# A change to a kernel

A Trainium2 kernel in raw Bass. Each change is traced through the code before it is run; then its result is given, and at the end why.

## The inputs

From the reference program:

~~~python
D_MODEL = 1024
BATCH = 1
SEQ = 512
DEPTH = 1
N_MEM = 256
D_MIX = D_MODEL
D_A = D_MIX // 4
D_B = D_MIX // 4
D_C = D_MIX // 2
H_A = 4
H_B = 4
H_C = 4
DH_A = D_A // H_A
DH_B = D_B // H_B
DH_C = D_C // H_C
CHUNK = 128
CONV_B = 31
CONV_C = 4
CONV_F = 3
N_XHEADS = 4
DH_X = D_MODEL // N_XHEADS
D_FF = ((8 * D_MODEL // 3 + 255) // 256) * 256
D_IN = 2 * D_A + 2 * D_B + 2 * D_C + 2 * H_C
RMS_EPS = 1e-6
LN_EPS = 1e-5
DEPTH_2 = 2
NSA_HEADS = 8
NSA_KV_GROUPS = 2
NSA_HPG = NSA_HEADS // NSA_KV_GROUPS
NSA_HEAD_DIM = 64
NSA_WIDTH = NSA_HEADS * NSA_HEAD_DIM
NSA_KV_WIDTH = NSA_KV_GROUPS * NSA_HEAD_DIM
NSA_N_KV = 6
CMP_BLOCK = 32
CMP_STRIDE = 16
SEL_BLOCK = 64
SEL_TOP_N = 16
WINDOW = 512
NSA_QBLOCK = 64
POOL_WINDOWS = (2, 4, 8, 16)
POOL_GROUPS = len(POOL_WINDOWS)
POOL_WIDTH = D_MODEL - NSA_WIDTH
POOL_GROUP_DIM = POOL_WIDTH // POOL_GROUPS
A_IN = NSA_WIDTH + NSA_N_KV * NSA_KV_WIDTH + 3 * NSA_HEADS + POOL_WIDTH
GLA_HEADS = 4
GLA_KEY_WIDTH = D_MODEL // 2
def setup_inputs(seed=0):
    out = dict(first_inputs(seed))
    for name, value in second_inputs(seed + 1).items():
        if name != "x":
            out[name + "_2"] = value
    return out
def setup_inputs(seed=0):
    import zlib
    import numpy as np
    out = dict(_drawn_inputs(seed))
    spreads = {}
    factors = {'b_igate': 64.0,
     'ln_a_g': 8.0,
     'ln_a_b': 8.0,
     'conv_b_b': 4.263,
     'gn_b_g': 8.0,
     'gn_b_b': 8.0,
     'conv_c_b': 3.972,
     'hn_c_g': 7.498,
     'skip_c': 8.0,
     'norm_x_g': 8.0,
     'norm_mem_g': 8.0,
     'norm_ffn_g': 4.052,
     'conv_f_b': 5.231,
     'a_cmp_pos_2': 7.066,
     'a_cmp_b1_2': 39.956,
     'c_gate_b_2': 5.258}
    for name, (base, spread) in spreads.items():
        noise = np.random.default_rng([zlib.crc32(name.encode()), seed]).standard_normal(out[name].shape)
        drawn = base * np.exp(spread * noise) if base else spread * noise
        out[name] = __import__('jax').numpy.asarray(drawn.astype(out[name].dtype))
    for name, factor in factors.items():
        out[name] = (out[name] * factor).astype(out[name].dtype)
    return out
~~~

## The kernel

This version passes the check below. Parts that the changes do not touch are left out, as marked.

~~~python
from contextlib import ExitStack
import numpy as np
import concourse.bass as bass
from concourse import mybir
F32 = mybir.dt.float32
F32R = mybir.dt.float32r
BF16 = mybir.dt.bfloat16
ACT = mybir.ActivationFunctionType
ALU = mybir.AluOpType
AX = mybir.AxisListType
P = 128
D = 1024
S = 512
MEM = 256
KC = D // P
# ... lines 16 to 25 left out
N_CMP, CMP_BLOCK, CMP_STRIDE = 31, 32, 16
# ... lines 27 to 49 left out
def chunks_before(name):
    return KC * NORMS.index(name)
# ... lines 52 to 59 left out
CONSTS = [("ident", P), ("causal_T", P), ("causal_neg", P), ("avg64", P), ("ones", P),
# ... lines 61 to 64 left out
BATCHES = [(tb, br, c0, n) for tb, n in enumerate((4, 2, 1, 1)) for br in range(2) for c0 in range(0, 4, n)]
# ... lines 66 to 80 left out
def weight_stream(i):
# ... lines 82 to 84 left out
    def add(w, cols, k0=0, kc=KC):
        tiles.append(tile_of(w, k0, kc, cols))
    def add_wide(w, width):
        per = TILE // width
        for k0 in range(0, KC, per):
            tiles.append(w[k0 * P:(k0 + per) * P].reshape(per, P, width).transpose(1, 0, 2).reshape(P, TILE))
# ... lines 91 to 190 left out
def shape_constants():
# ... lines 192 to 196 left out
    return pack(CONSTS, {
        "ident": np.eye(P), "causal_T": np.where(r[:, None] <= r[None, :], 0.0, NEG),
        "causal_neg": np.where(r[None, :] <= r[:, None], 0.0, NEG),
        "avg64": avg64, "ones": np.ones((P, P)), "row_sel": row_sel.reshape(4, 4 * P),
# ... lines 201 to 228 left out
def memory_map(nc):
    m = {}
    at = 16512
    def place(name, shape, dtype, offset):
        m[name] = nc.alloc_sbuf_tensor_at(name, [P] + shape, dtype, offset=offset, align_bytes=4)[:]
    def region(nbytes):
        nonlocal at
        start = at
        at += nbytes
        return start
    def fill(start, table):
        for name, shape in table:
            place(name, shape, F32, start)
            start += 4 * int(np.prod(shape))
        return start
    ring = region(4 * RING * TILE)
    place("raw", [RING, TILE], F32, ring)
    place("w_hi", [RING, KC, P], F32R, region(4 * RING * TILE))
    place("w_lo", [RING, KC, P], F32R, region(4 * RING * TILE))
    place("h", [KC, S], F32, region(4 * KC * S))
    x = region(8 * KC * S)
    place("x_hi", [KC, S], F32R, x)
    place("x_lo", [KC, S], F32R, x + 4 * KC * S)
    y = region(8 * KC * S)
    place("y_hi", [KC, S], F32R, y)
    place("y_lo", [KC, S], F32R, y + 4 * KC * S)
    place("z", [RING, S], F32, region(4 * RING * S))
    place("const", [columns(CONSTS)[1]], F32, region(4 * columns(CONSTS)[1]))
    place("par", [columns(PARAMS)[1]], F32, region(4 * columns(PARAMS)[1] + 140))
    place("alpha_b", [32], F32, region(4 * 32))
# ... lines 259 to 272 stand in the diff
    assert e <= end, (e, end)
    place("ya_hi", [2, S], F32R, e - 4 * (TB * 256 + 2 * S + 2 * (CONV_B - 1) + TB * 6 + TB * 2 + 3 * TB + 2 * TB * 4))
    place("ya_lo", [2, S], F32R, e - 4 * (TB * 256 + TB * 6 + TB * 2 + 3 * TB + 2 * TB * 4))
    fill(x, [("q_c", [S]), ("k_c", [S]), ("v_c", [TB, P + 1]), ("w_c", [TB, S]), ("p_c", [TB, S]), ("cell_tok", [TB, P])])
    place("row_t", [S], F32, arena - 4 * 4 * S)
    place("row_F", [S], F32, arena - 4 * 3 * S)
    place("row_em", [S], F32, arena - 4 * 2 * S)
    place("row_M", [S], F32, arena - 4 * S)
    place("mn_hi", [KC, MEM], F32R, y)
    place("mn_lo", [KC, MEM], F32R, y + 4 * KC * MEM)
    place("y_mix", [KC, S], F32, y + 4 * KC * S)
    m["u_a"], m["conv_b"], m["oc_gate"] = m["y_mix"][:, 0:2], m["y_mix"][:, 2:4], m["y_mix"][:, 4:8]
    place("q_x", [KC, S], F32, a)
    e = fill(a + 4 * KC * S, [("xa_neg", [4]), ("xa_sum", [4])])
    assert e <= end
    m["p_x"] = m["z"].rearrange("p b n -> p (b n)").rearrange("p (i t n) -> p i t n", i=2, t=TB)
    place("pt_x", [2, 2, S], F32, arena - 4 * 6 * S)
    fill(arena, [("g_in", [2, S + CONV_F - 1]), ("g_act", [2, S])])
    e = fill(arena, [("k_pair", [2, 3, S // 2]), ("e_c", [2, 2, 8, 32]), ("hid_k", [2, 32]), ("hid_v", [2, 4, 32]),
# ... lines 292 to 296 left out
    place("vc", [2, 4, 64], F32, arena + 4 * (3 * S + 1024 + 448 + 2 * S + TB * 4 * 64 + 4 * S + 4 * (S + 16)))
    place("pool_s", [2, S + 16], F32, arena)
    fill(x, [("p_n", [3, 2, S]), ("pt_n", [2, 2, S])])
    m["pct"] = m["z"].rearrange("p b n -> p (b n)").rearrange("p (j n) -> p j n", n=P)
    place("w_cmp", [2, CMP_BLOCK // 2, 64], F32, y)
    place("a_hl", [S], F32R, arena)
    e = fill(arena, [("a_g", [S]), ("q_g", [4, S]), ("k_g", [4, S]), ("v_g", [TB, D]), ("gz", [S]), ("gt", [S]),
# ... lines 304 to 306 left out
    place("gate_hl", [S], F32R, y + 4 * KC * S)
    place("state", [2, 7, 256], F32, y + 4 * (KC + 1) * S)
    place("y_tok", [TB, 256], F32, arena - 4 * 2 * S)
    place("y_gla", [4, S], F32, arena - 4 * 6 * S)
    place("out_tok", [TB, D], F32, x)
    e = fill(arena + 4 * 6 * S, [("close_g", [D]), ("close_b", [D]), ("close_stats", [TB, 2, 6]), ("close_mv", [TB, 2]),
# ... lines 313 to 316 left out
class Program:
# ... lines 318 to 321 left out
        self.misc = ctx.enter_context(nc.psum_tensor("misc", [P, 4, 512], F32))[:]
# ... lines 323 to 325 left out
    def norm_banks(self, name, n=S):
        if name == "mem":
            return self.misc[:, 0, MEM:2 * MEM], self.misc[:, 0, 0:n], [self.misc[:, b, 0:n] for b in (3, 1, 2)]
        if name == "mix":
            return self.misc[:, 2], self.misc[:, 1], [self.misc[:, 3], self.misc[:, 1], self.misc[:, 0]]
        fourth = (START[BEFORE_STAGE[name]] + 3) % RING
        return self.misc[:, 2], self.misc[:, 1], [self.misc[:, 3], self.misc[:, 1], self.acc[:, fourth]]
# ... lines 333 to 338 left out
    def sem(self, name):
        if name not in self.sems:
            self.sems[name] = self.ctx.enter_context(self.nc.semaphore(name))
        return self.sems[name]
    def view(self, name):
        for tensor, where in self.tables:
            if name in where:
                at, n = where[name]
                return tensor[:, at:at + n]
        raise KeyError(name)
    def col(self, name, c, rows=P):
        return self.view(name)[0:rows, c:c + 1]
class Parts:
    def __init__(self, first, n, rest):
        self.first, self.n, self.rest = first, n, rest
    def __getitem__(self, at):
        rows, k = at
        return self.first[rows, k] if k < self.n else self.rest[rows, k]
# ... lines 357 to 359 left out
    def __init__(self, engine, sem, base=0):
        self.engine, self.sem, self.base, self.n = engine, sem, base, 0
    def mark(self, instruction):
        instruction.then_inc(self.sem, 1)
        self.n += 1
        return self.n
# ... lines 366 to 372 left out
def bf(ap):
    return ap.bitcast(F32)
def tensor_program(pr, pe):
    nc, m, acc, misc, sem = pr.nc, pr.m, pr.acc, pr.misc, pr.sem
    mm, turn = nc.tensor.matmul, nc.tensor.transpose
    ident, ones = pr.view("ident"), pr.view("ones")
# ... lines 379 to 394 left out
    def opening(t0, first_tile, norm):
        opening_of(t0, first_tile, x_hi, x_lo, "norm_high", "norm_ready", chunks_before(norm))
        if norm in KEPT:
            pe.wait_ge(sem("norm_kept"), KC * (KEPT.index(norm) + 1))
    def opening_of(t0, first_tile, hi, lo, high, ready, before, kc=KC, also=None, ready_before=None):
# ... lines 400 to 414 left out
    def pair_opening(t0, hi, lo, high, ready, before, alone, free, also=None):
# ... lines 416 to 439 left out
    def tokens(t0, width, hi, lo, blocks, ready=None, beside=None, banks=None):
        per = TILE // width
        tiles = KC // per
        for j in range(tiles):
            pe.wait_ge(sem("weights_split"), t0 + j + 1)
            w_hi, w_lo = (m[w][:, (t0 + j) % RING].rearrange("p k n -> p (k n)") for w in ("w_hi", "w_lo"))
            for b in range(blocks):
                per_bank = 512 // width
                first, final = b % per_bank == 0, b % per_bank == per_bank - 1
                if banks is None:
# ... lines 450 to 452 left out
                else:
                    out = banks[b // per_bank][:, blk(b % per_bank, width)]
# ... lines 455 to 465 left out
    def late_opening(t0, first_tile, norm):
        slots = [(first_tile + j) % RING for j in range(3)]
        before = chunks_before(norm)
        for j in range(3):
# ... lines 470 to 476 left out
            if j == 1:
                sum_squares(norm)
        pe.wait_ge(sem("norm_ready"), before + KC)
        for slot in slots:
            mm(acc[:, slot], m["w_hi"][:, slot, KC - 1], x_hi[:, KC - 1], start=False, stop=False)
            mm(acc[:, slot], m["w_hi"][:, slot, KC - 1], x_lo[:, KC - 1], start=False, stop=False)
            mm(acc[:, slot], m["w_lo"][:, slot, KC - 1], x_hi[:, KC - 1], start=False, stop=True).then_inc(sem("tile_done"), 1)
    def stage(name, hi, lo, n, at=0, norm=None):
        if norm in LATE:
            late_opening(START[name], START[name], norm)
        elif norm:
            opening(START[name], START[name], norm)
        for i in range(3 if norm else 0, n):
            t = START[name] + at + i
            dense(t, t % RING, hi, lo)
    def sum_squares(name, n=S):
        pe.wait_ge(sem("norm_added"), chunks_before(name) + KC)
        mm(pr.norm_banks(name, n)[1], ones, pr.square_sums(name)[:, 0:n], start=True, stop=True).then_inc(sem("norm_summed"), 1)
    def sum_features(name, part):
        i = LAYER_NORMS.index(name)
        pe.wait_ge(sem("ln_sum"), 2 * i + part + 1)
# ... lines 498 to 508 stand in the diff
            mm(acc[:, slot], ones, m["const"][:, 0:S], start=True, stop=True)
    def unnormed(k, slots):
        pe.wait_ge(sem("plain_high"), k + 1)
        for slot in slots:
            mm(acc[:, slot], m["w_hi"][:, slot, k], y_hi[:, k], start=k == 0, stop=False)
            mm(acc[:, slot], m["w_lo"][:, slot, k], y_hi[:, k], start=False, stop=False)
        pe.wait_ge(sem("plain_low"), k + 1)
        for slot in slots:
            last = mm(acc[:, slot], m["w_hi"][:, slot, k], y_lo[:, k], start=False, stop=k == KC - 1)
            if k == KC - 1:
                last.then_inc(sem("tile_done"), 1)
    pe.wait_ge(sem("warm"), 1)
    for _ in range(4):
        mm(acc[:, 3], m["sum_h"][:, 0:P], m["sum_h"], start=True, stop=True)
    pe.wait_ge(sem("first_half"), 1)
    for k in range(HALF):
        unnormed(k, (0,))
    claim(0)
# ... lines 527 to 532 left out
    for k in range(KC):
        if k == 3:
            pe.wait_ge(sem("const_in"), 16)
            sum_squares("mix")
        unnormed(k, (2,))
    def memory_norm(k):
        if k == 6:
            pe.wait_ge(sem("norm_rstd"), 1)
            sum_squares("mem", MEM)
# ... lines 542 to 544 left out
    pe.wait_ge(sem("xconv"), 4)
    pe.wait_ge(sem("rows"), 2)
    for sb in range(TB):
        turn(misc[:, 0, blk(sb, 4)], m["z"][0:4, 0, blk(sb)], ident[0:4, 0:4])
    pe.wait_ge(sem("rows"), 4)
# ... lines 550 to 553 left out
    ws = pr.view("wsT").rearrange("p (h t) -> p h t", h=4)
    b_s, half_sel = pr.view("b_s"), pr.view("half_sel")
    row_sel = pr.view("row_sel").rearrange("p (h n) -> p h n", h=4)
    wqkv = pr.view("wqkv").rearrange("p (x h e) -> p x h e", x=3, h=4)
# ... lines 558 to 566 left out
    def mem_v(j):
# ... lines 568 to 575 left out
        bank = pr.values_bank(j // 2)
        for b in range(MEM // P):
            out = bank[:, blk(b, 256)]
# ... lines 579 to 585 left out
    def conv_mean(c):
        pe.wait_ge(sem("tap%d" % c), CONV_B)
        mm(misc[:, c], pr.view("avg64"), m["conv_b"][:, c], start=True, stop=True).then_inc(sem("std_mean"), 1)
    def conv_var(c):
        pe.wait_ge(sem("std_sq"), c + 1)
        mm(misc[:, c], pr.view("avg64"), m["sq"][:, c], start=True, stop=True).then_inc(sem("std_var"), 1)
# ... lines 592 to 609 left out
        xconv = m["xconv"][:, head]
# ... lines 611 to 648 left out
    pe.wait_ge(sem("norm_ready"), chunks_before("mem") + KC)
# ... lines 650 to 711 left out
    def x_values(head):
        pe.wait_ge(sem("xa_pt"), 2 * head + 2)
        for e in range(2):
# ... lines 715 to 721 left out
            bank = misc[:, e] if head == 3 else acc[:, 2 + e]
            for mb in range(2):
                last = mm(bank, m["mem_v"][:, mb, blk(c)], m["pt_x"][:, head % 2, mb], start=mb == 0, stop=mb == 1)
# ... lines 725 to 751 left out
        t0, n, before = START["glu%d" % g], GLU_GROUPS[g], sum(GLU_GROUPS[:g])
# ... lines 753 to 763 left out
    def nsa_tile(j, after=None):
# ... lines 765 to 772 left out
    for j in range(CMP_BLOCK // 2):
        for i in range(2):
            pairs = m["k_pair"][:, i].rearrange("p g (n r) -> p g n r", r=CMP_STRIDE // 2)
            part, at = j // (CMP_STRIDE // 2), j % (CMP_STRIDE // 2)
            made = mm(misc[blk(i, 64), 0, 0:3 * N_CMP].rearrange("p (g n) -> p g n", g=3), m["w_cmp"][:, i, j],
                      pairs[:, :, part:part + N_CMP, at], start=j == 0, stop=j == CMP_BLOCK // 2 - 1)
# ... lines 779 to 787 left out
    cmp_w2, rows_k, rows_v = pr.view("cmp_w2"), blk(0, 64), blk(1, 64)
# ... lines 789 to 812 left out
    pool_w = pr.view("pool_w").rearrange("p (g n) -> p g n", g=4)
# ... lines 814 to 843 left out
    def n_values(b):
        tb, br, c0, heads = BATCHES[b]
        bank = misc[:, 2 + tb % 2]
        if br == 0 and c0 == 0:
# ... lines 848 to 851 left out
            for c in range(4):
                for g in range(2):
                    mm(bank[blk(g, 64), blk(c)], m["vc"][:, g, c], m["pct"][:, 2 * tb + g], start=c == 0, stop=False)
        pe.wait_ge(sem("n_pt"), b + 1)
        for sb in range(tb + 1):
            for g in range(2):
                pt = m["pt_n"][:, b % 2, g, 0:heads * (tb + 1) * P].rearrange("p (i s n) -> p i s n", i=heads, n=P)
                last = mm(bank[blk(g, 64), c0 * P:(c0 + heads) * P], m["v_br"][:, sb, 2 * br + g], pt[:, :, sb],
# ... lines 860 to 866 left out
    tokens(t0 + 13, 256, x_hi, x_lo, TB, beside=first_scores, banks=(misc[:, 0], misc[:, 3]))
# ... lines 868 to 935 left out
    def residual_turned(bank, b, half):
        for i in range(HALF):
            mm(bank[:, blk(i)], m["h"][:, HALF * half + i, blk(b)], ident, start=i == 0, stop=False, is_transpose=True)
    def closing(name, norm, high):
# ... lines 940 to 947 left out
        def products(bank, t, b, j):
            w_hi, w_lo = (m[w][:, t % RING].rearrange("p k n -> p (k n)") for w in ("w_hi", "w_lo"))
            for i in range(2):
                k = 2 * j + i
                mm(bank, y_hi[:, k, blk(b)], w_hi[:, blk(i, 512)], start=False, stop=False)
                mm(bank, y_hi[:, k, blk(b)], w_lo[:, blk(i, 512)], start=False, stop=False)
                last = mm(bank, y_lo[:, k, blk(b)], w_hi[:, blk(i, 512)], start=False, stop=k == KC - 1)
# ... lines 955 to 968 left out
        pe.sem_inc(sem("tile_done"), 1)
# ... lines 970 to 1026 left out
    def o_bank(head, tb):
        bank = misc[:, 2 + tb // 2] if head == 3 else acc[:, 2 + tb // 2]
        return bank[:, blk(tb % 2, 256)]
# ... lines 1030 to 1046 left out
    def gla_feature(head, e):
# ... lines 1048 to 1053 left out
        bank = misc[:, c // 7]
        for tb in range(TB):
            last = turn(bank[:, blk(tb)], m["y_tok"][:, tb, blk(e)], ident)
# ... lines 1057 to 1099 left out
def scalar_program(pr, act):
    nc, m, acc, misc, sem = pr.nc, pr.m, pr.acc, pr.misc, pr.sem
    f = nc.scalar.activation
    z = m["z"]
    own = Own(act, sem("act_step"))
    def out(t, slot, dst, func=ACT.Copy, src=None, **more):
        act.wait_ge(sem("tile_done"), t + 1)
        f(dst, acc[:, slot] if src is None else src, func, **more).then_inc(sem("tile_out"), 1)
    def out_wide(t, last, dst, func=ACT.Copy, src=None):
# ... lines 1109 to 1111 left out
        own.link(f(dst, src, ACT.Ln, bias=eps, scale=scale))
        f(dst, dst, ACT.Exp, scale=-0.5).then_inc(sem(name), 1)
    def square(name, k, src, n=S):
        if k >= 3:
            act.wait_ge(sem("norm_added"), chunks_before(name) + k - 1)
        dst = m["sq"][:, k % 2, 0:n] if k else pr.norm_banks(name, n)[0]
        f(dst, src[:, k], ACT.Square).then_inc(sem("norm_sq"), 1)
    def high_chunks(name, high, keep, chunks=range(KC + 1)):
        before = chunks_before(name)
# ... lines 1121 to 1129 left out
    def rms_rstd(name, n=S):
        rstd, summed, _ = pr.norm_banks(name, n)
        act.wait_ge(sem("norm_summed"), NORMS.index(name) + 1)
        rsqrt(rstd, summed, 1.0 / D, RMS_EPS, "norm_rstd")
    def rms_high(name, hi, n=S, chunks=range(KC + 1)):
        banks = pr.norm_banks(name, n)[2]
        def high(k):
            f(hi[:, k], banks[k % 3], ACT.Copy).then_inc(sem("norm_high"), 1)
        high_chunks(name, high, None, chunks)
    def residual_rms(name, t0, gain):
        logs()
        for k in range(KC):
            act.wait_ge(sem("tile_out"), t0 + k + 1)
            if k >= 2:
                act.wait_ge(sem("norm_ready"), chunks_before(name) + k - 1)
            own.link(f(pr.late_bank(k), m["h"][:, k], ACT.Copy, scale=pr.col(gain, k)))
            f(m["x_hi"][:, k], pr.late_bank(k), ACT.Copy).then_inc(sem("norm_high"), 1)
            square(name, k, m["h"])
        act.wait_ge(sem("norm_summed"), NORMS.index(name) + 1)
        rsqrt(m["r_late"], pr.norm_banks(name)[1], 1.0 / D, RMS_EPS, "norm_rstd")
    def residual_ln(name, t0):
        logs()
        i = LAYER_NORMS.index(name)
# ... lines 1153 to 1164 stand in the diff
        bias, at = name[:3] + "_b", KC * (name[3] == "b")
        alpha_b = m["alpha_b"][:, 16 * (name[2] == "2"):]
        def high(k):
            f(m["x_hi"][:, k], banks[k % 3], ACT.Identity, bias=pr.col(bias, at + k)).then_inc(sem("norm_high"), 1)
        def keep(k):
            f(m["h"][:, k], banks[k % 3], ACT.Identity, scale=ALPHA, bias=alpha_b[:, at + k:at + k + 1])\
                .then_inc(sem("norm_kept"), 1)
        high_chunks(name, high, keep)
    logs()
    act.wait_ge(sem("par_in"), 16)
    for k in range(KC):
        act.wait_ge(sem("x_in%d" % (k // 2)), 16)
        if k >= 2:
            act.wait_ge(sem("plain_low"), k - 1)
        own.link(f(pr.late_bank(k), m["h"][:, k], ACT.Copy, scale=pr.col("norm_mix_g", k)))
        f(m["y_hi"][:, k], pr.late_bank(k), ACT.Copy).then_inc(sem("plain_high"), 1)
    for k in range(KC):
        square("mix", k, m["h"])
    rstd, summed, _ = pr.norm_banks("mix")
    act.wait_ge(sem("norm_summed"), 1)
    rsqrt(m["r_late"], summed, 1.0 / D, RMS_EPS, "r_mix")
    act.wait_ge(sem("r_mix"), 1)
    f(rstd, m["r_late"], ACT.Copy).then_inc(sem("norm_rstd"), 1)
# ... lines 1188 to 1199 left out
        act.wait_ge(sem("xconv_pre"), c + 1)
        f(m["xconv"][:, c], misc[:, c, :], ACT.Silu).then_inc(sem("xconv"), 1)
# ... lines 1202 to 1208 left out
    own.link(f(rt, rt, ACT.Exp, scale=-1.0))
# ... lines 1210 to 1214 left out
    f(m["g_col"], misc[:, 0, 0:16].rearrange("p (b h) -> p b h", b=TB), ACT.Copy, scale=-1.0)\
# ... lines 1216 to 1234 left out
    def qkv_out(head):
        for x, dst in enumerate((m["q_c"], m["k_c"])):
            act.wait_ge(sem("qkv"), 3 * head + x + 1)
            f(dst, misc[:, x, :], ACT.Copy, scale=(float(P) ** -0.5, 1.0)[x]).then_inc(sem("qkv_out"), 1)
        act.wait_ge(sem("qkv"), 3 * head + 3)
        f(m["v_c"][:, :, 0:P], acc[:, 2].rearrange("p (b n) -> p b n", b=TB), ACT.Copy).then_inc(sem("qkv_out"), 1)
    def mem_k(c):
        out(START["mem_kv"] + K_TILE[c], 0, m["mem_k"][:, c], src=acc[:, 0, 0:MEM])
    def mem_v(quarter):
        act.wait_ge(sem("tile_done"), START["mem_kv"] + V_TILE[2 * quarter + 1] + 1)
        f(m["mem_v"][:, :, blk(quarter, 256)], pr.values_bank(quarter).rearrange("p (b n) -> p b n", b=2), ACT.Copy)\
# ... lines 1246 to 1249 left out
    def cell_gain(head):
        act.wait_ge(sem("cell_turned"), head + 1)
        bank = acc[:, 3]
        f(bank, bank, ACT.Copy, scale=pr.col("hn_c_g", head)).then_inc(sem("cell_gained"), 1)
# ... lines 1254 to 1260 left out
    for c in range(2):
        act.wait_ge(sem("std_centred"), c + 1)
        f(m["sq"][:, c], m["conv_b"][:, c], ACT.Square).then_inc(sem("std_sq"), 1)
# ... lines 1264 to 1275 left out
    for c in range(2):
        f(m["ya_hi"][:, c], m["y_mix"][:, c], ACT.Copy).then_inc(sem("y_high"), 1)
# ... lines 1278 to 1288 left out
    for c in range(2, KC):
        if c >= 4:
            act.wait_ge(sem("cell_y"), c - 3)
        f(m["y_hi"][:, c], m["y_mix"][:, c], ACT.Copy).then_inc(sem("y_high"), 1)
# ... lines 1293 to 1302 left out
    def x_probabilities(head):
# ... lines 1304 to 1306 left out
        for mb in range(2):
            f(m["pt_x"][:, head % 2, mb], misc[:, 2 + mb, :], ACT.Copy).then_inc(sem("xa_pt"), 1)
    def x_high(head):
        for e in range(2):
            c = 2 * head + e
            act.wait_ge(sem("xa_o"), c + 1)
            f(m["y_hi"][:, c], misc[:, e] if head == 3 else acc[:, 2 + e], ACT.Copy).then_inc(sem("xa_high"), 1)
# ... lines 1314 to 1326 left out
    def glu_group(g):
        t0, before = START["glu%d" % g], sum(GLU_GROUPS[:g])
        for j in range(GLU_GROUPS[g]):
# ... lines 1330 to 1335 left out
            f(m["y_hi"][:, j], acc[:, up], ACT.Copy).then_inc(sem("glu_high"), 1)
# ... lines 1337 to 1345 left out
    own.link(f(m["r_col"], misc[:, 3, 0:TB], ACT.Copy))
    act.wait_ge(sem("gates_turned"), 1)
    f(m["gate_t"], misc[:, 2, 0:P].rearrange("p (b n) -> p b n", b=TB)[:, :, 0:24], ACT.Copy).then_inc(sem("gate_t"), 1)
# ... lines 1349 to 1357 left out
    for g in range(2):
        f(m["kc"][blk(g, 64), g], misc[blk(g, 64), 1, 0:32], ACT.Copy).then_inc(sem("cmp_kv_out"), 1)
# ... lines 1360 to 1363 left out
    def pool_high(g):
        act.wait_ge(sem("pool_o"), g + 1)
        f(m["y_hi"][:, 4 + g], (misc[:, 2], misc[:, 3], acc[:, 3], misc[:, 2])[g], ACT.Copy, scale=pr.col("pool_scale", g))\
# ... lines 1367 to 1378 left out
    def n_high(tb):
        act.wait_ge(sem("n_values"), last_of(tb) + 1)
        f(m["y_hi"][:, 0:4, blk(tb)], misc[:, 2 + tb % 2].rearrange("p (j n) -> p j n", j=4), ACT.Copy)\
# ... lines 1382 to 1387 left out
    for tb in range(TB):
        last = f(m["v_br"][:, tb],
                 misc[:, 3 * (tb // 2), blk(tb % 2, 256)].rearrange("p (r n) -> p r n", n=64), ACT.Copy,
# ... lines 1391 to 1394 left out
    f(m["pct"][:, 0:4], misc[:, 1, :].rearrange("p (j n) -> p j n", j=4), ACT.Copy).then_inc(sem("cmp_pt"), 1)
    pool_high(1)
    for b in range(len(BATCHES)):
# ... lines 1398 to 1404 left out
        f(m["pt_n"][:, b % 2, :, 0:n], misc[:, 0:2, 0:n], ACT.Copy).then_inc(sem("n_pt"), 1)
# ... lines 1406 to 1413 left out
    def mlp(name, norm):
        def up(g):
            for j in range(8):
# ... lines 1417 to 1422 left out
                f(m["y_hi"][:, j], acc[:, slot], ACT.Copy).then_inc(sem(name + "_high"), 1)
# ... lines 1424 to 1431 left out
    f(m["a_hl"][0:96], acc[0:96, t0 % RING], ACT.Copy).then_inc(sem("gla_a_high"), 1)
# ... lines 1433 to 1445 left out
        own.link(f(gt, gt, ACT.Exp, scale=-1.0))
# ... lines 1447 to 1458 left out
    def v_out(part):
        t = t0 + 9 + 4 * part
        for b in range(TB):
            if b < TB - 1:
                act.wait_ge(sem("gla_v"), (TB - 1) * part + b + 1)
                f(m["v_g"][:, b, blk(part, 512)], acc[:, (t + b) % RING], ACT.Copy).then_inc(sem("tile_out"), 1)
            else:
                out_wide(t + b, t + 3, m["v_g"][:, b, blk(part, 512)])
# ... lines 1467 to 1487 left out
    def gla_kd(head):
# ... lines 1489 to 1491 left out
        f(m["kd_tok"][:, head % 2], misc[:, 3, :].rearrange("p (b n) -> p b n", b=TB), ACT.Copy).then_inc(sem("gla_kd"), 1)
    def o_bank(head, tb):
        bank = misc[:, 2 + tb // 2] if head == 3 else acc[:, 2 + tb // 2]
        return bank[:, blk(tb % 2, 256)]
# ... lines 1496 to 1524 left out
    def y_high(first, end):
        act.wait_ge(sem("gla_o"), 16)
        for c in range(first, end):
            act.wait_ge(sem("gla_gained"), c + 1)
            f(m["y_hi"][:, c], m["r_g"][c], ACT.Copy).then_inc(sem("gla_high"), 1)
# ... lines 1530 to 1543 left out
def vector_program(pr, dve):
    nc, m, acc, misc, sem = pr.nc, pr.m, pr.acc, pr.misc, pr.sem
    v = nc.vector
    z, h, xt = m["z"], m["h"], m["xt"]
    own = Own(dve, sem("dve_step"))
    def split(src, hi, lo, name, step=own):
        step.link(v.tensor_copy(hi, src))
        v.tensor_tensor(lo, src, bf(hi), ALU.subtract).then_inc(sem(name), 1)
    def add_squares(name, k, n=S):
        if k == 0:
            return
        before = chunks_before(name)
        running = pr.norm_banks(name, n)[0]
        dve.wait_ge(sem("norm_sq"), before + k + 1)
        if k > 1:
            dve.wait_ge(sem("norm_added"), before + k)
        elif before:
            dve.wait_ge(sem("norm_summed"), NORMS.index(name))
        v.tensor_tensor(running if k < KC - 1 else pr.square_sums(name)[:, 0:n], running, m["sq"][:, k % 2, 0:n], ALU.add)\
            .then_inc(sem("norm_added"), 1 if k > 1 else 2)
    def scaled_chunks(name, scale, low, also=None):
        before = chunks_before(name)
# ... lines 1566 to 1580 left out
    def rms(name, src, gain, hi, lo, n=S, also=None):
        rstd, _, banks = pr.norm_banks(name, n)
        def scale(k):
            return v.scalar_tensor_tensor(banks[k % 3], src[:, k], pr.col(gain, k), rstd, ALU.mult, ALU.mult)
        def low(k):
            return v.tensor_tensor(lo[:, k], banks[k % 3], bf(hi[:, k]), ALU.subtract)
        scaled_chunks(name, scale, low, also)
    def residual_rms(name, add):
        def low(k):
            dve.wait_ge(sem("norm_high"), chunks_before(name) + k + 1)
            v.tensor_tensor(m["x_lo"][:, k], pr.late_bank(k), bf(m["x_hi"][:, k]), ALU.subtract).then_inc(sem("norm_ready"), 1)
        for k in range(KC):
# ... lines 1593 to 1595 left out
            if k >= 2:
                add_squares(name, k - 1)
        low(KC - 1)
        add_squares(name, KC - 1)
    def residual_ln(name, t0, add):
        i = LAYER_NORMS.index(name)
        total, part, sums = m["sum_h"], misc[:, 3, :], misc[:, 0, :]
        rstd, summed, banks = pr.norm_banks(name)
        for k in range(HALF):
            add(k, part if k == 0 else None)
            if k:
                dve.wait_ge(sem("tile_out"), t0 + k + 1)
                if k < HALF - 1:
                    own.link(v.tensor_tensor(part, part, h[:, k], ALU.add))
                else:
                    v.tensor_tensor(total, part, h[:, k], ALU.add).then_inc(sem("ln_sum"), 1)
        dve.wait_ge(sem("ln_mean"), 2 * i + 1)
        for k in range(HALF):
            v.scalar_tensor_tensor(h[:, k], sums, -1.0 / (HALF * P), h[:, k], ALU.mult, ALU.add)\
                .then_inc(sem("ln_centred"), 1)
        for k in range(HALF, KC):
            own.mark(v.scalar_tensor_tensor(h[:, k], sums, -1.0 / (HALF * P), h[:, k], ALU.mult, ALU.add))
        own.mark(v.scalar_tensor_tensor(part, sums, -1.0 / P, total, ALU.mult, ALU.add))
        own.settle()
        for k in range(HALF, KC):
            add(k)
            dve.wait_ge(sem("tile_out"), t0 + k + 1)
# ... lines 1623 to 1646 stand in the diff
        scaled_chunks(name, scale, low, next_centre)
    def take(t, slot, c, first=None):
        dve.wait_ge(sem("tile_out"), t)
        dve.wait_ge(sem("tile_done"), t + 1)
        if first is not None:
            own.link(v.tensor_tensor(first, acc[:, slot], h[:, c], ALU.add))
        v.tensor_tensor(h[:, c], acc[:, slot], h[:, c], ALU.add).then_inc(sem("tile_out"), 1)
    def out_late(t, slot, dst, src=None, factor=None):
        dve.wait_ge(sem("tile_out"), t)
        dve.wait_ge(sem("tile_done"), t + 1)
        src = acc[:, slot] if src is None else src
        r = m["r_late"][0:src.shape[0]]
        if factor is None:
            v.tensor_tensor(dst, src, r, ALU.mult).then_inc(sem("tile_out"), 1)
        else:
            v.scalar_tensor_tensor(dst, src, factor, r, ALU.mult, ALU.mult).then_inc(sem("tile_out"), 1)
    def stage_add(name):
        def add(k, first=None):
            t = START[name] + k
            take(t, t % RING, k, first)
        return add
    v.memset(m["sum_h"], 1.0).then_inc(sem("warm"), 1)
    for k in range(KC):
        dve.wait_ge(sem("plain_high"), k + 1)
        v.tensor_tensor(m["y_lo"][:, k], pr.late_bank(k), bf(m["y_hi"][:, k]), ALU.subtract).then_inc(sem("plain_low"), 1)
    for k in range(1, KC):
        add_squares("mix", k)
    def unnormed_out(k):
        if k in (0, 1, 3):
            t = (0, 1, None, 2)[k]
            dve.wait_ge(sem("tile_out"), t)
            dve.wait_ge(sem("tile_done"), t + 1)
            v.tensor_tensor(m["xc"][:, t, CONV_C - 1:], acc[:, t], m["r_late"], ALU.mult).then_inc(sem("tile_out"), 1)
    dve.wait_ge(sem("r_mix"), 1)
    rms("mix", h, "norm_mix_g", m["x_hi"], m["x_lo"], also=unnormed_out)
    for k in range(1, KC):
        add_squares("mem", k, MEM)
    own.mark(v.memset(m["b_in"][:, :, 0:CONV_B - 1], 0.0))
# ... lines 1685 to 1690 stand in the diff
    ws = pr.view("wsT").rearrange("p (h t) -> p h t", h=4)
    own.settle()
    def conv_step(dst, src, w, bias, add):
        if bias is not None:
            return v.tensor_scalar(dst, src, w, bias, ALU.mult, ALU.add)
        return v.scalar_tensor_tensor(dst, src, w, add, ALU.mult, ALU.add)
    dve.wait_ge(sem("norm_high"), 2 * KC)
    for pair in range(2):
        dve.wait_ge(sem("tile_out"), (2, 4)[pair])
        before = own.n
        for j in range(CONV_C):
            for i in range(2):
                c = 2 * pair + i
                if j:
                    own.settle(before + 2 * (j - 1) + i + 1)
                step = conv_step(misc[:, c, :], m["xc"][:, c, j:j + S], pr.col("conv_c_w", 4 * j + c),
                                 pr.col("conv_c_b", c) if j == 0 else None, misc[:, c, :])
                if j < CONV_C - 1:
                    own.mark(step)
                else:
                    step.then_inc(sem("xconv_pre"), 1)
# ... lines 1712 to 1717 left out
    def rows():
        dve.wait_ge(sem("row_ln"), 1)
        own.link(v.scalar_tensor_tensor(fr, fr, 0.0, row("row_t"), ALU.min, ALU.subtract))
        v.tensor_tensor_scan(row("row_F"), fr, fr, 0.0, ALU.add, ALU.min).then_inc(sem("rows"), 1)
        dve.wait_ge(sem("rows"), 1)
        v.tensor_tensor(li, row("row_F"), li, ALU.subtract).then_inc(sem("rows"), 1)
        dve.wait_ge(sem("rows"), 2)
        v.tensor_tensor_scan(row("row_M"), li, li, 0.0, ALU.min, ALU.min).then_inc(sem("rows"), 1)
        dve.wait_ge(sem("rows"), 3)
        v.tensor_tensor(row("row_em"), row("row_F"), row("row_M"), ALU.subtract).then_inc(sem("rows"), 1)
        for head in range(4):
            own.mark(v.scalar_tensor_tensor(ws[:, head], pr.view("causal_T"), -1.0, ws[:, head], ALU.is_ge, ALU.mult))
    def long_taps(first, end):
        for j in range(first, end):
            for c in range(2):
                if j:
                    dve.wait_ge(sem("tap%d" % c), j)
                conv_step(misc[:, 2 + c, :] if j < CONV_B - 1 else m["conv_b"][:, c], m["b_in"][:, c, j:j + S],
                          pr.col("conv_b_w", 2 * j + c), pr.col("conv_b_b", c) if j == 0 else None, misc[:, 2 + c, :])\
                    .then_inc(sem("tap%d" % c), 1)
# ... lines 1738 to 1748 left out
    def values_centred():
        own.settle()
        dve.wait_ge(sem("v_a_stats"), 1)
        for tb in range(TB):
            own.mark(v.scalar_tensor_tensor(vt[:, tb], vt[:, tb], mv[:, tb, 0:1], pr.view("ln_a_g"),
                                            ALU.subtract, ALU.mult))
    def values_normed():
        own.settle()
        dve.wait_ge(sem("v_a_rstd"), 1)
        for tb in range(TB):
            last = v.scalar_tensor_tensor(vt[:, tb], vt[:, tb], m["v_rstd"][:, tb:tb + 1], pr.view("ln_a_b"),
# ... lines 1760 to 1763 left out
    def conv_centred():
        for c in range(2):
            dve.wait_ge(sem("std_mean"), c + 1)
            v.tensor_tensor(m["conv_b"][:, c], m["conv_b"][:, c], misc[:, c, :], ALU.subtract)\
# ... lines 1768 to 1771 left out
    def cell_diagonal(head):
        dve.wait_ge(sem("w_off"), 3 * head + 3)
        dve.wait_ge(sem("row_cols_out"), 1)
        for sb in range(TB):
            if head:
                dve.wait_ge(sem("p_c"), 4 * head)
            v.scalar_tensor_tensor(m["w_c"][:, sb, blk(sb)], acc[:, 3, blk(sb)], m["g_col"][:, sb, head:head + 1],
                                   pr.view("causal_T"), ALU.add, ALU.add).then_inc(sem("w_masked"), 1)
    def cell_weights(head):
        for sb, bank, at, counted in ((0, misc[:, 0], 0, 1), (1, misc[:, 1], 0, 2), (3, misc[:, 1], 3 * P, 2),
# ... lines 1782 to 1785 left out
            v.tensor_tensor(m["p_c"][:, sb, sb * P:], bank[:, at:at + n], m["w_c"][:, sb, sb * P:], ALU.mult)\
# ... lines 1787 to 1789 left out
    def cell_norm(head):
# ... lines 1791 to 1803 left out
        own.settle()
        own.link(v.tensor_tensor(s, r, mv[:, :, 1], ALU.mult))
        v.tensor_tensor(s, s, r, ALU.mult).then_inc(sem("cell_var"), 1)
        if head == 0:
            conv_centred()
        if head < 3:
            cell_diagonal(head + 1)
        dve.wait_ge(sem("cell_root"), head + 1)
        own.link(v.tensor_tensor(s, s, r, ALU.mult))
        if head:
            dve.wait_ge(sem("cell_turned"), head)
        for tb in range(TB):
            last = v.tensor_scalar(m["cell_tok"][:, tb], sums(tb)[:, 0:P], mv[:, tb, 0:1], s[:, tb:tb + 1],
                                   ALU.subtract, ALU.mult)
            if tb < TB - 1:
                own.mark(last)
        last.then_inc(sem("cell_norm"), 1)
    def cell_final(head):
        bank = acc[:, 3]
# ... lines 1823 to 1832 stand in the diff
    own.link(v.memset(m["v_c"][:, :, P:], 1.0))
    long_taps(29, CONV_B)
    values_centred()
    cell_weights(0)
    cell_norm(0)
    values_normed()
    for head in range(1, 4):
        cell_weights(head)
        if head == 1:
            gate(0)
            gate(1)
        cell_final(head - 1)
        cell_norm(head)
    for c in range(2):
        dve.wait_ge(sem("y_high"), c + 1)
        v.tensor_tensor(m["ya_lo"][:, c], m["y_mix"][:, c], bf(m["ya_hi"][:, c]), ALU.subtract).then_inc(sem("y_ready"), 1)
    for c in range(2):
        dve.wait_ge(sem("std_rstd"), c + 1)
        v.tensor_tensor(m["conv_b"][:, c], m["conv_b"][:, c], misc[:, c, :], ALU.mult).then_inc(sem("std_scaled"), 1)
    cell_final(3)
    for c in range(2, KC):
        dve.wait_ge(sem("y_high"), c + 1)
        v.tensor_tensor(m["y_lo"][:, c], m["y_mix"][:, c], bf(m["y_hi"][:, c]), ALU.subtract).then_inc(sem("y_ready"), 1)
    residual_rms("xat", stage_add("mix_out"))
    for j, bias in enumerate(("ln1_b", "ln2_b")):
        own.mark(v.tensor_scalar(m["alpha_b"][:, blk(j, 16)], pr.view(bias), ALPHA, None, ALU.mult))
    own.mark(v.tensor_scalar(m["alpha_g"], pr.view("final_g"), ALPHA, None, ALU.mult))
# ... lines 1860 to 1875 left out
    def x_low(head):
        for e in range(2):
            c = 2 * head + e
            dve.wait_ge(sem("xa_high"), c + 1)
            v.tensor_tensor(m["y_lo"][:, c], misc[:, e] if head == 3 else acc[:, 2 + e], bf(m["y_hi"][:, c]), ALU.subtract)\
# ... lines 1881 to 1904 left out
    conv_w = pr.view("conv_f_w").rearrange("p (j f) -> p j f", j=CONV_F)
    conv_bias = pr.view("conv_f_b")
    def glu_group(g):
        t0, before = START["glu%d" % g], sum(GLU_GROUPS[:g])
        for j in range(GLU_GROUPS[g]):
# ... lines 1910 to 1923 left out
            v.tensor_tensor(m["y_lo"][:, j], up, bf(m["y_hi"][:, j]), ALU.subtract).then_inc(sem("glu_hidden"), 1)
            dve.wait_ge(sem("glu_hidden"), before + j + 1)
            dve.sem_inc(sem("tile_out"), 1)
# ... lines 1927 to 1938 left out
    pos = pr.view("cmp_pos").rearrange("p (i j) -> p i j", i=2)
# ... lines 1940 to 1944 left out
    for i in range(2):
# ... lines 1946 to 1948 left out
        for odd in range(2):
            for g in range(2):
                rows = blk(g, 64)
                last = v.tensor_tensor(m["k_pair"][blk(odd, 64), i, g], acc[rows, t % RING].rearrange(by_two, two=2)[:, odd],
                                       m["r_late"][rows].rearrange(by_two, two=2)[:, odd], ALU.mult)
# ... lines 1954 to 1961 left out
    dve.sem_inc(sem("cmp_zeroed"), 1)
# ... lines 1963 to 1972 left out
    inv = pr.view("pool_inv").rearrange("p (g t) -> p g t", g=4)
    def pool_step(g, k):
        u = m["u_n"][:, g]
        summed = m["pool_s"][:, g % 2]
# ... lines 1977 to 1982 left out
        elif k == g + 1:
            own.link(v.tensor_tensor(other[:, 0:16], summed[:, 16:32], inv[:, g], ALU.mult))
        elif k == g + 2:
            own.link(v.tensor_tensor(u[:, 16:32], other[:, 0:16], u[:, 16:32], ALU.subtract))
        else:
            v.scalar_tensor_tensor(u[:, 32:], summed[:, 32:], 1.0 / 2 ** (g + 1), u[:, 32:], ALU.mult, ALU.subtract)\
# ... lines 1989 to 2006 left out
    dve.sem_inc(sem("n_const"), 1)
# ... lines 2008 to 2011 left out
    neg = pr.view("cmp_neg").rearrange("p (h b n) -> p h b n", h=2, b=2)[:, :, :, 0:N_CMP]
    seen = pr.view("cmp01").rearrange("p (h b n) -> p h b n", h=2, b=2)[:, :, :, 0:N_CMP]
# ... lines 2014 to 2018 left out
    for half in range(2):
# ... lines 2020 to 2025 left out
        v.tensor_tensor(flat, flat, spread(mx), ALU.subtract).then_inc(sem("cmp_gap"), 1)
# ... lines 2027 to 2042 left out
    def pool_low(g):
        dve.wait_ge(sem("pool_high"), g + 1)
        v.scalar_tensor_tensor(m["y_lo"][:, 4 + g], (misc[:, 2], misc[:, 3], acc[:, 3], misc[:, 2])[g],
                               pr.col("pool_scale", g), bf(m["y_hi"][:, 4 + g]), ALU.mult, ALU.subtract)\
# ... lines 2047 to 2066 left out
    def n_low(tb):
        dve.wait_ge(sem("n_y_high"), tb + 1)
        v.tensor_tensor(m["y_lo"][:, 0:4, blk(tb)], misc[:, 2 + tb % 2].rearrange("p (j n) -> p j n", j=4),
                        bf(m["y_hi"][:, 0:4, blk(tb)]), ALU.subtract).then_inc(sem("n_y"), 1)
# ... lines 2071 to 2096 left out
    def mlp(name, norm):
        def up(g):
            for j in range(8):
# ... lines 2100 to 2103 left out
                v.tensor_tensor(m["y_lo"][:, j], acc[:, slot], bf(m["y_hi"][:, j]), ALU.subtract)\
# ... lines 2105 to 2119 left out
    v.tensor_tensor(m["a_hl"][low_rows], acc[low_rows, t0 % RING], bf(m["a_hl"][low_rows]), ALU.subtract)\
        .then_inc(sem("tile_out"), 1)
    gate_w2, low_rows = pr.view("gate_w2"), slice(32, 48)
    v.tensor_copy(m["gate_hl"][0:96], gate_w2[0:96]).then_inc(sem("gate_split"), 1)
    dve.wait_ge(sem("gate_split"), 1)
    v.tensor_tensor(m["gate_hl"][low_rows], gate_w2[low_rows], bf(m["gate_hl"][low_rows]), ALU.subtract)\
        .then_inc(sem("gate_split"), 1)
    own.mark(v.memset(m["att_g"], 0.0))
    def gate_sums(head):
        gz, gt, gb = gate_buffers(m, head)
        dve.wait_ge(sem("gla_ln"), head + 1)
        own.link(v.scalar_tensor_tensor(gz, gz, 0.0, gt, ALU.min, ALU.subtract))
        v.tensor_tensor_scan(gb, pr.view("keep"), gz, 0.0, ALU.mult, ALU.add).then_inc(sem("gla_b"), 1)
    def gated_inputs(head):
# ... lines 2134 to 2139 left out
        v.tensor_tensor(gz.rearrange("p (n c) -> p n c", c=GLA_CHUNK),
                        per_chunk[:, :, GLA_CHUNK - 1:].to_broadcast([P, 8, GLA_CHUNK]), per_chunk, ALU.subtract)\
# ... lines 2142 to 2152 left out
    def gla_local(head):
# ... lines 2154 to 2156 left out
        for odd in range(2):
            rows = blk(odd, 64)
            v.tensor_tensor(m["att_g"][rows, head % 2, :, blk(odd, 64)], misc[rows, 0, 0:256].rearrange("p (b n) -> p b n", b=TB),
                            pr.view("gla01")[rows].unsqueeze(1).to_broadcast([64, TB, GLA_CHUNK]), ALU.mult)\
# ... lines 2161 to 2173 left out
    def o_bank(head, tb):
        bank = misc[:, 2 + tb // 2] if head == 3 else acc[:, 2 + tb // 2]
        return bank[:, blk(tb % 2, 256)]
# ... lines 2177 to 2210 left out
    def y_low(first, end):
        for c in range(first, end):
            dve.wait_ge(sem("gla_high"), c + 1)
            v.tensor_tensor(m["y_lo"][:, c], m["r_g"][c], bf(m["y_hi"][:, c]), ALU.subtract).then_inc(sem("gla_y"), 1)
# ... lines 2215 to 2223 left out
    def closing_norm(b, pieces):
# ... lines 2225 to 2228 left out
        centred = []
        for bank, at, width in pieces:
            part = slice(at, at + width)
            centred.append(own.mark(v.scalar_tensor_tensor(m["out_tok"][:, b, part], bank[:, at % 512:at % 512 + width], mean,
                                                           m["close_g"][:, part], ALU.subtract, ALU.mult)))
        dve.wait_ge(sem("close_rstd"), b + 1)
        for done, (bank, at, width) in zip(centred, pieces):
            part = slice(at, at + width)
            own.settle(done)
            v.scalar_tensor_tensor(m["out_tok"][:, b, part], m["out_tok"][:, b, part], r, m["close_b"][:, part],
# ... lines 2239 to 2248 left out
def gpsimd_program(pr, pool):
    nc, m, sem = pr.nc, pr.m, pr.sem
    def split(slot, t, turn):
# ... lines 2252 to 2254 left out
        pool.sem_inc(sem("tile_claimed"), 1)
# ... lines 2256 to 2258 left out
        nc.gpsimd.tensor_tensor(m["w_lo"][:, slot].rearrange("p k n -> p (k n)"), m["raw"][:, slot], bf(hi),
                                ALU.subtract).then_inc(sem("weights_split"), 1)
    pool.wait_ge(sem("weights_in0"), 16)
    for half in range(2):
# ... lines 2263 to 2266 left out
        nc.gpsimd.tensor_tensor(lo, raw, bf(hi), ALU.subtract)\
            .then_inc(sem("first_half") if half == 0 else sem("weights_split"), 1)
    pool.sem_inc(sem("weights_high"), 1)
# ... lines 2270 to 2276 left out
def sync_program(pr, sp):
    m, sem, dram = pr.m, pr.sem, pr.dram
# ... lines 2279 to 2304 left out
    parts = [(b, blk(half, 512)) for b in range(TB - 1) for half in range(2)] + [(TB - 1, blk(q, 256)) for q in range(4)]
    for n, (b, part) in enumerate(parts):
        sp.wait_ge(sem("out_ready"), n + 1)
        sp.dma_start(dram["out"][:, b, part], m["out_tok"][:, b, part]).then_inc(sem("stored"), 16)
    sp.wait_ge(sem("stored"), 16 * len(parts))
def build(nc, dram):
    with ExitStack() as ctx:
        pr = Program(nc, ctx, dram)
        block = ctx.enter_context(nc.Block())
        @block.sync
        def _(sp):
            sync_program(pr, sp)
        @block.gpsimd
        def _(pool):
            gpsimd_program(pr, pool)
        @block.scalar
        def _(act):
            scalar_program(pr, act)
        @block.vector
        def _(dve):
            vector_program(pr, dve)
        @block.tensor
        def _(pe):
# ... lines 2328 to 2345 left out
~~~

## The check

Each version is built for the chip and then run in the instruction-level simulator with its race detector on. The run must end, and the outputs must be finite and agree with the reference within bounds. A version can fail by a data race, a semaphore race, a deadlock, NaN or inf, wrong values, a read of memory that it has not written, or a refusal by the build. The simulator fills memory that was never written with NaN and refuses most reads of bytes that still belong to an earlier tile.

## Change 1, to the kernel above

~~~diff
--- before.py
+++ after.py
@@ -259,14 +259,17 @@
     place("alpha_g", [KC], F32, region(4 * KC))
     place("ident_h", [P], BF16, region(2 * P))
     place("causal_h", [P], BF16, region(2 * P))
+    place("ones_r", [P], F32R, region(4 * P))
     small = region(4 * max(columns(SMALL1)[1], columns(SMALL2)[1]))
     place("small1", [columns(SMALL1)[1]], F32, small)
     place("small2", [columns(SMALL2)[1]], F32, small)
     arena = fill(at, [("sq", [2, S]), ("xt", [2, S]), ("r_late", [S]), ("mean", [S])])
+    place("sum_hl", [2, S], F32R, arena - 4 * 4 * S)
     end = nc.sbuf_usable_end
     a = fill(arena, [("mem_k", [KC, MEM]), ("mem_v", [2, D])])
     place("mem_in", [KC, MEM], F32, arena)
     fill(a, [("sum_sq", [S]), ("sum_h", [S])])
+    place("sq_hl", [2, S], F32R, a)
     e = fill(a, [("xc", [4, S + CONV_C - 1]), ("xconv", [4, S]), ("b_in", [2, S + CONV_B - 1]), ("v_tok", [TB, 256]),
                  ("v_stats", [TB, 6]), ("v_mv", [TB, 2]), ("v_rstd", [TB]), ("g_col", [TB, 4]), ("em_col", [TB, 4]),
                  ("cell_r", [TB]), ("cell_s", [TB])])
@@ -498,11 +501,16 @@
         if part == 0:
             mm(misc[:, 0, :], ones, m["sum_h"], start=True, stop=True).then_inc(sem("ln_mean"), 1)
             return
-        mm(misc[:, 0, :], ones, m["sum_h"], start=True, stop=False)
         first = START[BEFORE_STAGE[name]]
+        summed = pr.norm_banks(name)[1]
+        for x, (bank, parts) in enumerate(((misc[:, 0, :], "sum_hl"), (summed, "sq_hl"))):
+            pe.wait_ge(sem("ln_low"), 2 * i + x + 1)
+            for part in range(2):
+                mm(bank, m["ones_r"], m[parts][:, part], start=part == 0, stop=False)
         pe.wait_ge(sem("tile_out"), first)
         mm(misc[:, 0, :], ones, m["h"][:, KC - 1], start=False, stop=True).then_inc(sem("ln_mean"), 1)
-        sum_squares(name)
+        pe.wait_ge(sem("norm_sq"), chunks_before(name) + KC)
+        mm(summed, ones, m["sq"][:, (KC - 1) % 2], start=False, stop=True).then_inc(sem("norm_summed"), 1)
         idle_products(4, first % RING)
     def idle_products(n, slot=0):
         for _ in range(n):
@@ -1153,12 +1161,16 @@
         for k in range(HALF):
             act.wait_ge(sem("ln_centred"), HALF * i + k + 1)
             square(name, k, m["h"])
+        rstd, _, banks = pr.norm_banks(name)
         for k in range(HALF, KC):
+            if k == KC - 1:
+                act.wait_ge(sem("ln_sum"), 2 * i + 2)
+                f(m["sum_hl"][:, 0], misc[:, 3, :], ACT.Copy).then_inc(sem("ln_high"), 1)
+                act.wait_ge(sem("norm_added"), chunks_before(name) + KC - 1)
+                f(m["sq_hl"][:, 0], rstd, ACT.Copy).then_inc(sem("ln_high"), 1)
             act.wait_ge(sem("tile_out"), t0 + k + 1)
             square(name, k, m["h"])
-        rstd, _, banks = pr.norm_banks(name)
         act.wait_ge(sem("ln_mean"), 2 * i + 2)
-        act.wait_ge(sem("norm_added"), chunks_before(name) + KC - 1)
         f(m["sq"][:, 0], misc[:, 0, :], ACT.Square, scale=1.0 / D).then_inc(sem("ln_mean_sq"), 1)
         act.wait_ge(sem("ln_var"), i + 1)
         rsqrt(rstd, rstd, 1.0, LN_EPS, "norm_rstd")
@@ -1623,24 +1635,30 @@
             if k < KC - 2:
                 own.link(v.tensor_tensor(part, part, h[:, k], ALU.add))
             elif k < KC - 1:
-                v.tensor_tensor(total, part, h[:, k], ALU.add).then_inc(sem("ln_sum"), 1)
+                v.tensor_tensor(part, part, h[:, k], ALU.add).then_inc(sem("ln_sum"), 1)
             if k == HALF:
                 for early in range(1, HALF):
                     add_squares(name, early)
-            add_squares(name, k)
+            if k < KC - 1:
+                add_squares(name, k)
+            if k == KC - 2:
+                for x, (whole, parts) in enumerate(((part, "sum_hl"), (rstd, "sq_hl"))):
+                    dve.wait_ge(sem("ln_high"), 2 * i + x + 1)
+                    v.tensor_tensor(m[parts][:, 1], whole, bf(m[parts][:, 0]), ALU.subtract).then_inc(sem("ln_low"), 1)
+        dve.sem_inc(sem("norm_added"), 1)
         gain, at = name[:3] + "_g", KC * (name[3] == "b")
         dve.wait_ge(sem("norm_summed"), NORMS.index(name) + 1)
         dve.wait_ge(sem("ln_mean_sq"), i + 1)
         v.scalar_tensor_tensor(rstd, summed, 1.0 / D, m["sq"][:, 0], ALU.mult, ALU.subtract).then_inc(sem("ln_var"), 1)
         def centre(k):
             return own.mark(v.scalar_tensor_tensor(h[:, k], sums, -1.0 / D, h[:, k], ALU.mult, ALU.add))
-        centred = [centre(k) for k in range(3)]
+        centred = [centre(k) for k in range(2)]
         def scale(k):
             own.settle(centred[k])
             return v.scalar_tensor_tensor(banks[k % 3], h[:, k], pr.col(gain, at + k), rstd, ALU.mult, ALU.mult)
         def next_centre(k):
-            if k + 3 < KC:
-                centred.append(centre(k + 3))
+            if k + 2 < KC:
+                centred.append(centre(k + 2))
         def low(k):
             return v.scalar_tensor_tensor(m["x_lo"][:, k], banks[k % 3], pr.col(name[:3] + "_b", at + k),
                                           bf(m["x_hi"][:, k]), ALU.add, ALU.subtract)
@@ -1685,6 +1703,7 @@
     dve.wait_ge(sem("const_in"), 16)
     own.mark(v.tensor_copy(m["ident_h"], pr.view("ident")))
     own.mark(v.tensor_copy(m["causal_h"], pr.view("causal_neg")))
+    own.mark(v.tensor_copy(m["ones_r"], pr.view("ones")))
     rms("mem", m["mem_in"], "norm_mem_g", m["mn_hi"], m["mn_lo"], MEM)
     own.mark(v.memset(m["xc"][:, :, 0:CONV_C - 1], 0.0))
     dve.wait_ge(sem("small1_in"), 16)
@@ -1823,10 +1842,11 @@
         dve.wait_ge(sem("cell_gained"), head + 1)
         own.link(v.scalar_tensor_tensor(bank, m["xconv"][:, head], pr.col("skip_c", head), bank, ALU.mult, ALU.add))
         v.tensor_tensor(m["y_mix"][:, 4 + head], bank, m["oc_gate"][:, head], ALU.mult).then_inc(sem("cell_y"), 1)
-    rows()
     dve.wait_ge(sem("tile_out"), 8)
     dve.wait_ge(sem("xconv"), 4)
-    long_taps(0, 27)
+    long_taps(0, 5)
+    rows()
+    long_taps(5, 27)
     value_stats()
     long_taps(27, 29)
     cell_diagonal(0)
~~~

### Trace

1. The hunks, in order.
- Memory map: adds `ones_r` (F32R, 512 bytes), `sum_hl` [2, S] at `arena - 4*4*S`, and `sq_hl` [2, S] at `a`.
- `sum_features`, part 1: four products of `ones_r` with `sum_hl`/`sq_hl`, plus `ones` with h[7] and with sq[:, 1]. It waits on `ln_low`, `tile_out` and `norm_sq`, and increments `ln_mean` and `norm_summed`.
- Scalar `residual_ln`: two Copies with `ln_high` before the work of k = 7; the late wait on `norm_added` goes.
- Vector `residual_ln`: the second-half sum stays in `part`; `add_squares(7)` goes; two subtractions carry `ln_low`; a `sem_inc` on `norm_added` is added; the centring lead drops from 3 to 2.
- Vector setup: a copy of `ones` to `ones_r`.
- Vector order: `rows()` moves between `long_taps(0, 5)` and `long_taps(5, 27)`.

2. Space. `ones_r` moves `small`, `arena` and all later addresses up 512 bytes. The overlays at `arena - ...`, `a` and `e - ...` move together. The printed asserts `e <= end` guard the limit, but the tables and `columns(...)` are left out, so the total cannot be formed. A 512-byte growth is small.

3. Where does `sum_hl` lie? `at` is advanced to the end of `small`, then `arena = fill(at, ...)` places sq (4096 bytes), xt (4096), r_late (2048), mean (2048). So arena = at + 12288, and arena - 8192 = at + 4096, exactly the start of `xt`. `sum_hl` is 4096 bytes and covers `xt` and nothing else. `sq` ends below it and r_late starts at arena - 4096. `row_t` and `row_F` use these bytes earlier.
`xt` is named in the vector program as `xt = m["xt"]`; its uses are left out. In the printed lines of `residual_ln`, nothing touches `xt`. `y_tok` starts at arena - 4096, and `y_gla`, at arena - 12288, spans six rows, so it covers `xt`, but belongs to the GLA stage and ends before or starts after a layer norm by way of `y_hi`, `y_lo` and the closing products. `pt_x` also starts at arena - 12288 and spans [2, 2, S] = 8192 bytes, through `xt`; attention's products precede the output stage whose `tile_out` the norm awaits.

4. Where does `sq_hl` lie? At `a` the passing code places sum_sq (2048 bytes) and sum_h (2048). `sq_hl[:, 0]` is `sum_sq` and `sq_hl[:, 1]` is `sum_h`. Question: is either name live while `sq_hl` is written? `total = m["sum_h"]` is written at the end of the first half, read by PE in part 0, and read by Vector in `own.mark(v.scalar_tensor_tensor(part, sums, -1.0 / P, total, ...))`. `sq_hl[:, 1]` is written by Vector at k = 6. PE's read finished before `ln_mean` reached 2i + 1, which Vector awaited. The Vector read is followed by `own.settle()`. This one is closed.
`sum_sq` is presumably `square_sums`, whose definition is left out; its only printed writer in the running sum is k = KC - 1, now removed for layer norms. `sq_hl[:, 0]` is written by Scalar after `norm_added`. Its earlier reader, `sum_squares` of the preceding RMS norm, completed with `norm_summed` long before. q_x also begins at `a`, and its readers are earlier attention products.

5. Counts of `norm_added`. For one norm, before = chunks_before = 8n. `add_squares` does nothing at k = 0, adds 2 at k = 1, and 1 at each k = 2..7: 2 + 6 = 8. The new code runs k = 1..6 giving 2 + 5 = 7, then `dve.sem_inc(sem("norm_added"), 1)` makes 8. The total for the next norm is kept.
Scalar awaits `chunks_before + KC - 1` = before + 7 before copying `rstd`. That is reached exactly by k = 6's add, so the running sum through chunk 6 is complete. No later writer of `running` runs before the copy.
Can the sem_inc run early? Vector reaches it after both `ln_high` waits, hence after the Scalar wait for before + 7 passed, but a sequencer increment does not await engine instructions. The adds were complete by then, so the order of increments is fixed.
`square(7)` awaits `norm_added` >= before + 6, met by k = 5's add (2 + 4 = 6), which read sq[:, 1]; k = 7 writes sq[:, 1]. That is right.

6. Is the running sum `rstd`? `norm_banks` returns misc[:, 2], misc[:, 1], and three others for layer norms. `running = pr.norm_banks(name, n)[0]` is misc[:, 2]; `rstd` is the same bank. Square k = 0 writes it directly. So `rstd` holds the sum of squares 0..6, and sq[:, 1] holds square 7. `summed` then receives hi + lo + square 7 through all-ones weights, three products with start on the first and stop on the last. Value right.

7. `misc[:, 0]`, the mean. `part` after hunk 4 holds the centred second-half sum through k = 6, with `ln_sum` marking the completed add. Scalar awaits `ln_sum` >= 2i + 2: part 0 gave 2i + 1, so this is the second. Copy gives F32R high, Vector subtracts `bf(high)`, then PE multiplies both and adds h[7] by `ones` in F32 once `tile_out` reaches `first` = START of the next stage. Accumulation spans banks misc 0 and misc 1, distinct, so interleaved groups do not clear each other.
But reads of `sums` (misc[:, 0]) by Vector precede the new start=True: the centrings of h[4..7] and `part` were settled with `own.settle()` before later adds, and PE's wait on `ln_low` follows that. The first-half centrings are covered because Scalar awaits `ln_centred` before squares and the sums follow.

8. Bank conflicts. Scalar reads misc 3 while Vector may be adding squares on misc 2: different banks. Vector at k = 6: after the `part` add, `add_squares(6)` touches misc 2, then it waits `ln_high`. Scalar reads misc 2 after the count before + 7; Vector then awaits `ln_high` 2i + 2 before reading misc 2. Vector reads misc 3 after Scalar's first copy. Scalar's second copy reads misc 2 concurrently: different. PE writes misc 0 and misc 1 meanwhile. `banks` are misc 3, misc 1 and acc[fourth].
Later, `scale(0)` writes misc 3 after Vector's own subtraction; scaled behind `norm_rstd`. `scale(1)` writes misc 1, whose reader `ln_var` produced `rstd`; Scalar's rsqrt awaits `ln_var`, so closed.

9. `tile_out` for the last chunk. Does Vector's `add(7)` depend on PE? `take` awaits `tile_out` >= t and `tile_done` >= t + 1, both prior to PE's `sum_features`. No cycle: Vector k = 6 waits Scalar `ln_high`, which waits `ln_sum` and `norm_added`; Scalar's square(6) needs `tile_out` t0 + 7 from k = 6's take, already issued, and `norm_added`. PE's product of `tile_done` for tile 7 precedes `sum_features(…, 1)` or is independent. Vector `add_squares(6)` awaits `norm_sq` >= before + 7, given by Scalar's square(6), which precedes the copies. No deadlock.
`pe.wait_ge(sem("norm_sq"), before + KC)` is met by square(7). `sq[:, 0]` is then overwritten by the mean's Square after `ln_mean` 2i + 2; its last reader was the k = 6 add, which Scalar awaited at before + 7.

10. `norm_summed` still rises by one per norm. Vector awaits it before reading `summed`. Scalar's square into `rstd` in the next norm is unaffected. Does Vector's `rstd` write at `ln_var` race Scalar's copy? It follows `ln_high`. `ln_mean_sq` orders misc 0: Scalar reads misc 0, Vector awaits that, then centres.

11. Centring lead. Initially centred = [0, 1]. `next_centre(k)` appends k + 2 for k = 0..5, giving eight. `scale(k)` needs centred[k]. The order of calls in `scaled_chunks` is left out; with lead 3 an `also(k)` after scale(k) suffices, and with lead 2 it does if `also(k)` comes before `scale(k + 2)`. If `scale(k + 1)` is issued ahead of `also(k)`, the list holds k + 2 entries, indices to k + 1, which suffices. The centre of h[7] and h[0] awaits PE's read of h[7] via `norm_summed`/`ln_mean`.

12. Operand kinds. The F32R matmul pairs `ones_r` with F32R moving operands; both are written by engines in F32R, as `w_hi`/`x_hi` are. The h[7] and sq products stay F32 on F32. A low part rounded to F32R loses only a small remainder. `ones_r` is written behind `const_in` with `own.mark`, then `own.settle()` follows; PE reads it much later behind `ln_low`, after that settle.

13. `rows()` moved. It reads `fr`, `li`, rows at arena - 8192 upward, and awaits `row_ln`. `long_taps(0, 5)` writes misc 2 and misc 3 and reads `b_in`. It needs `tile_out` 8 and `xconv` 4. Question: does Scalar's `tile_out` up to 8 or `xconv` 4 wait on `rows`? PE awaits `xconv` 4, then `rows` 2 before its turns; tiles before that are already done. In passing code `rows()` ran first; a Scalar or PE wait on `rows` before tile 8 would hang. The printed PE order places `xconv` 4 before `rows`; Scalar's lines show xconv's Silu, then the row Ln/Exp, then `g_col` after turns. Whether tile 8's exit lies after a `rows` wait is in lines left out.
`ws` marks in `rows()` fall later; `long_taps` uses tap semaphores, with each tap step awaiting count j, so splitting at 5 keeps tap counts: at j = 5 it awaits 5. Their `own` marks are settled by `values_centred` and others.
Bank use: taps now hold misc 2 and 3 while `rows` is pending; PE turns into misc 0. xconv's Silu reads of misc 2 and 3 are closed by `xconv` 4.

14. Forecast. No fault follows from the printed lines. The riskiest new access is Scalar's copy of the running squares in misc 2, closed by `act.wait_ge(sem("norm_added"), chunks_before(name) + KC - 1)`, with Vector held by `ln_high`. The remaining doubts are the unseen order around tile 8 against `rows`, and other users of the `xt` bytes. A pass is expected.

Verdict before the run: it passes the check (chance of passing: 72 in 100).

### Result

The version passed the check. It also gave the right result on a Trainium2 chip.

## Why change 1 passed

A near version failed with a data race:

~~~text
PsumBankConflict: PSUM bank conflict (core 0): DVE WRITE(misc) and the earlier Activation READ(misc) both use PSUM bank 6, partitions 0-31, and nothing orders them: the earlier instruction is Activation instruction #59 and engine DVE is only synchronized with Activation instructions through #56.
Prior Instruction I-440 : ACT Activation wait:S[xconv_pre]>=3 out=[dt.float32@xconv_79_set+1024:[[2048, 128], [1, 512]]] in=[dt.float32@misc_set+1024:[[2048, 128], [1, 512]], 0, 1, 0] func=ActivationFunctionType.Silu  update:S[xconv]++1
[cut]
~~~

From that version to this one:

~~~diff
--- before.py
+++ after.py
@@ -1843,8 +1843,8 @@
         own.link(v.scalar_tensor_tensor(bank, m["xconv"][:, head], pr.col("skip_c", head), bank, ALU.mult, ALU.add))
         v.tensor_tensor(m["y_mix"][:, 4 + head], bank, m["oc_gate"][:, head], ALU.mult).then_inc(sem("cell_y"), 1)
+    dve.wait_ge(sem("tile_out"), 8)
+    dve.wait_ge(sem("xconv"), 4)
     long_taps(0, 5)
     rows()
-    dve.wait_ge(sem("tile_out"), 8)
-    dve.wait_ge(sem("xconv"), 4)
     long_taps(5, 27)
     value_stats()
~~~

`long_taps` writes `misc[:, 2 + c, :]`, so its first taps take misc banks 2 and 3. Scalar reads those same banks for xconv: `f(m["xconv"][:, c], misc[:, c, :], ACT.Silu)`, at c = 2 and c = 3. For these banks, moving taps ahead of `rows()` is safe only because `dve.wait_ge(sem("xconv"), 4)` still stands before `long_taps(0, 5)`; each Silu increments `xconv`, so 4 means all four reads are done.

The near version differs only in putting that wait, and the one on `tile_out`, after `rows()`. Its message names the resulting pair: a DVE write of misc in bank 6 against Activation I-440, a Silu waiting on `xconv_pre` >= 3 (c = 2) that reads misc at offset 1024, which is 2 x 512, misc bank 2. DVE was synchronized through #56, the Silu is #59. In the kernel before the change both waits stood between `rows()` and `long_taps(0, 27)`.

The deciding rule is in the message and in the Trainium skill's PSUM page: two engines must not touch one bank and quadrant unordered. The layer-norm rewrite holds by its `ln_high`, `ln_low` and `norm_added` counts.

The trace in hindsight. The forecast was right. Step 13 decided it: "xconv's Silu reads of misc 2 and 3 are closed by `xconv` 4" is the order the near version lacks, though step 14 ranked another access as riskiest.

Three details are false. Step 3: y_gla "spans six rows"; it is placed as `[4, S]`, four rows, 8192 bytes, still covering `xt`. Step 6: "three others"; the list holds misc 3, misc 1 and an acc bank, so misc 1 repeats, as step 8 has it. Step 7: `part` "holds the centred second-half sum"; it starts from `total` less `sums` / P, the centred first-half sum, so it sums chunks 0 to 6; step 1's "second-half sum" is the same slip.

Steps 3, 4, 11 and 13 rested partly on left-out lines. The pass settles the doubts on tile 8 against `rows` and on `xt` for the simulator; the chip result was right too.

To carry over. When work is moved earlier on one engine, list the PSUM banks it writes and check that the wait for the other engine's last read of each bank still stands before the first moved instruction.
